# A change to a kernel

A Trainium2 kernel in Tile. Each change is traced through the code before it is run; then its result is given, and at the end why.

## The inputs

From the reference program:

~~~python
D_MODEL = 1024
BATCH = 1
SEQ = 512
DEPTH = 1
HEAD_DIM = 64
NSA_HEADS = 8
NSA_KV = 2
SWA_HEADS = 8
SWA_KV = 1
CMP_STRIDE = 16
CMP_LEN = 2 * CMP_STRIDE
CMP_HIDDEN = 256
SEL_LEN = 64
SEL_TOPN = 16
SEL_LOCAL = 2
NSA_WINDOW = 512
SWA_WINDOW = 128
Q_BLOCK = 128
D_FF = 2816
ROPE_THETA = 10000.0
RMS_EPS = 1e-6
FFN_HALF = 0.5
NEG_INF = -1e30
FORCE = 1e9
NSA_Q_W = NSA_HEADS * HEAD_DIM
NSA_KV_W = NSA_KV * HEAD_DIM
NSA_GATE_W = 3 * NSA_HEADS
SWA_Q_W = SWA_HEADS * HEAD_DIM
SWA_KV_W = SWA_KV * HEAD_DIM
IN_WIDTHS = (NSA_Q_W, NSA_KV_W, NSA_KV_W, NSA_KV_W, NSA_KV_W, NSA_KV_W, NSA_KV_W, NSA_GATE_W,
             SWA_Q_W, SWA_KV_W, SWA_KV_W, D_MODEL, D_MODEL)
kernel_name = 'hybrid_nsa_swa_sink_macaron'
_drawn_inputs = setup_inputs
def setup_inputs(seed: int = 0) -> dict:
    key = jax.random.key(seed)
    ks = jax.random.split(key, 24)
    f32 = jnp.float32
    def w(k, shape, fan_in):
        return jax.random.normal(k, shape, f32) * fan_in ** -0.5
    def gain(k, shape):
        return 1.0 + 0.02 * jax.random.normal(k, shape, f32)
    w_in_width = sum(IN_WIDTHS)
    return {
        'x': jax.random.normal(ks[0], (BATCH, SEQ, D_MODEL), f32),
        'positions': jnp.broadcast_to(jnp.arange(SEQ, dtype=jnp.int32), (BATCH, SEQ)),
        'norm_ffn1': gain(ks[1], (DEPTH, D_MODEL)),
        'ffn1_gate': w(ks[2], (DEPTH, D_MODEL, D_FF), D_MODEL),
        'ffn1_up': w(ks[3], (DEPTH, D_MODEL, D_FF), D_MODEL),
        'ffn1_down': w(ks[4], (DEPTH, D_FF, D_MODEL), D_FF),
        'norm_mix': gain(ks[5], (DEPTH, D_MODEL)),
        'w_in': w(ks[6], (DEPTH, D_MODEL, w_in_width), D_MODEL),
        'cmp_pe_k': 0.1 * jax.random.normal(ks[7], (DEPTH, CMP_LEN, HEAD_DIM), f32),
        'cmp_k_w1': w(ks[8], (DEPTH, CMP_LEN * HEAD_DIM, CMP_HIDDEN), CMP_LEN * HEAD_DIM),
        'cmp_k_w2': w(ks[9], (DEPTH, CMP_HIDDEN, HEAD_DIM), CMP_HIDDEN),
        'cmp_pe_v': 0.1 * jax.random.normal(ks[10], (DEPTH, CMP_LEN, HEAD_DIM), f32),
        'cmp_v_w1': w(ks[11], (DEPTH, CMP_LEN * HEAD_DIM, CMP_HIDDEN), CMP_LEN * HEAD_DIM),
        'cmp_v_w2': w(ks[12], (DEPTH, CMP_HIDDEN, HEAD_DIM), CMP_HIDDEN),
        'swa_sinks': jax.random.normal(ks[13], (DEPTH, SWA_HEADS), f32),
        'w_branch_a': w(ks[14], (DEPTH, NSA_Q_W, D_MODEL), NSA_Q_W),
        'w_branch_b': w(ks[15], (DEPTH, SWA_Q_W, D_MODEL), SWA_Q_W),
        'w_out': w(ks[16], (DEPTH, D_MODEL, D_MODEL), D_MODEL),
        'norm_ffn2': gain(ks[17], (DEPTH, D_MODEL)),
        'ffn2_gate': w(ks[18], (DEPTH, D_MODEL, D_FF), D_MODEL),
        'ffn2_up': w(ks[19], (DEPTH, D_MODEL, D_FF), D_MODEL),
        'ffn2_down': w(ks[20], (DEPTH, D_FF, D_MODEL), D_FF),
        'norm_final': gain(ks[21], (D_MODEL,)),
    }
def setup_inputs(seed=0):
    import zlib
    import numpy as np
    out = dict(_drawn_inputs(seed))
    spreads = {}
    factors = {'norm_ffn1': 6.123,
     'norm_mix': 8.0,
     'cmp_pe_k': 8.0,
     'cmp_pe_v': 21.508,
     'swa_sinks': 64.0,
     'norm_ffn2': 7.318,
     'norm_final': 7.504}
    for name, (base, spread) in spreads.items():
        noise = np.random.default_rng([zlib.crc32(name.encode()), seed]).standard_normal(out[name].shape)
        drawn = base * np.exp(spread * noise) if base else spread * noise
        out[name] = jnp.asarray(drawn.astype(out[name].dtype))
    for name, factor in factors.items():
        out[name] = (out[name] * factor).astype(out[name].dtype)
    return out
~~~

## The kernel

This version passes the check below. Parts that the changes do not touch are left out, as marked.

~~~python
import math
from contextlib import ExitStack
from itertools import chain
import concourse.bass as bass
import concourse.tile as tile
from concourse import mybir
from concourse._compat import with_exitstack
F32 = mybir.dt.float32
F32R = mybir.dt.float32r
I32 = mybir.dt.int32
AF = mybir.ActivationFunctionType
OP = mybir.AluOpType
AX = mybir.AxisListType
S = 512
D = 1024
KD = D // 128
DFF = 2816
NF = DFF // 128
EPS = 1e-6
THIRDS = ((0, 8), (8, 16), (16, 22))
# ... lines 21 to 26 stand in the diff
TWO_PI = 2 * math.pi
MAGIC = 1.5 * 2.0 ** 23
def parts(x):
    out = []
    for _ in range(3):
# ... lines 32 to 39 left out
def f32(ap):
    return ap.bitcast(F32)
class Weights:
    SLOTS = 4
    AHEAD = 2
    RAW = 4
    def __init__(self, tc, ctx):
        self.nc = tc.nc
        self.raw_pool = ctx.enter_context(tc.tile_pool(name="wraw", bufs=self.RAW))
        pool = ctx.enter_context(tc.tile_pool(name="wring", bufs=1))
        self.hi = pool.tile([128, self.SLOTS, 8, 128], F32R, name="whi")
        self.lo = pool.tile([128, self.SLOTS, 8, 128], F32R, name="wlo")
        self.blocks = []
# ... lines 53 to 58 stand in the diff
        while len(self.raw) <= n and len(self.raw) < len(self.blocks):
            ap, nk, ncol = self.blocks[len(self.raw)]
            t = self.raw_pool.tile([128, 8, 128], F32, name="raw")
            self.nc.sync.dma_start(t[:, :nk, :ncol], ap)
            self.raw.append(t)
    def prep(self, n):
        nc = self.nc
        while self.prepped <= n and self.prepped < len(self.blocks):
            i = self.prepped
            self.load(i + self.RAW - 1)
            _, nk, ncol = self.blocks[i]
            src = self.raw[i][:, :nk, :ncol]
# ... lines 71 to 77 stand in the diff
        self.prep(i + self.AHEAD)
        self.pos += 1
        s = i % self.SLOTS
        return self.hi[:, s], self.lo[:, s]
    def next_pair(self):
        i = self.pos
        assert i % 2 == 0
        self.prep(i + 1 + self.AHEAD)
        self.pos += 2
        s = i % self.SLOTS
        return self.hi[:, s:s + 2], self.lo[:, s:s + 2]
def flat(t):
    return t.rearrange("p a b -> p (a b)")
def dram(ap, offset, pattern):
    return bass.AP(tensor=ap.tensor, offset=ap.offset + offset, ap=pattern)
def cols(w, width, r0, nk, c0, n):
    return dram(w, r0 * width + c0, [[width, 128], [128 * width, nk], [1, n]])
# ... lines 95 to 98 left out
    def add(self, *gens):
        self.queue.extend(gens)
# ... lines 101 to 110 left out
    def until(self, n):
        while len(self.queue) > n:
            for _ in self.queue.pop(0):
                pass
@with_exitstack
def layer(ctx, tc, a, out, dbg=None):
    nc = tc.nc
    tensor, scalar, vector, gpsimd = nc.tensor, nc.scalar, nc.vector, nc.gpsimd
    const = ctx.enter_context(tc.tile_pool(name="const", bufs=1))
    main = ctx.enter_context(tc.tile_pool(name="main", bufs=1))
    psum = ctx.enter_context(tc.tile_pool(name="psum", bufs=2, space=bass.MemoryType.PSUM))
    W = Weights(tc, ctx)
# ... lines 123 to 132 stand in the diff
        tensor.matmul(out, lhsT, rhs, start=start, stop=stop)
# ... lines 134 to 142 stand in the diff
                W.plan(cols(a[f"ffn{n}_down"], D, f0 * 128, f1 - f0, d * 128, 128), f1 - f0)
    def plan_in(c0, n):
# ... lines 145 to 151 stand in the diff
    for n in ("cmp_k_w1", "cmp_v_w1"):
# ... lines 153 to 160 stand in the diff
        W.plan(cols(a["w_branch_a"], D, 0, 4, d * 128, 128), 4)
    for d in range(KD):
        plan_in(C_GA + d * 128, 128)
        plan_in(C_GB + d * 128, 128)
# ... lines 165 to 169 left out
    uh = main.tile([128, KD, S], F32R, name="uh")
    ul = main.tile([128, KD, S], F32R, name="ul")
    G = main.tile([128, 16, S], F32R, name="G")
# ... lines 173 to 178 stand in the diff
    vector.memset(mhalf, -0.5)
    gpsimd.affine_select(ident, ones, pattern=[[-1, 128]], compare_op=OP.is_equal, fill=0.0, base=0,
                         channel_multiplier=1)
# ... lines 182 to 187 left out
    tkc = const.tile([128, 4, 64], F32, name="tkc")
    tks = const.tile([128, 4, 64], F32, name="tks")
# ... lines 190 to 192 left out
    sink = const.tile([128, 2, 8], F32, name="sink")
    mask_n = const.tile([128, 512], F32, name="mask_n")
    mask_s = const.tile([128, 256], F32, name="mask_s")
    mask_c = const.tile([128, 4, 32], F32, name="mask_c")
    seen = const.tile([128, 1], F32, name="seen")
    fold = const.tile([128, 192], F32, name="fold")
    s2, fold_e, fold_o = fold[:, 64:128], fold[:, 64:192], fold[:, 0:128]
    def build_masks():
# ... lines 201 to 208 left out
        gpsimd.memset(mask_c, 0.0)
        gpsimd.affine_select(mask_c, mask_c, pattern=[[128, 4], [-16, 32]], compare_op=OP.is_ge, fill=BIG,
                             base=-31, channel_multiplier=1)
# ... lines 212 to 219 stand in the diff
        pc = p.tile([128, 1], I32, name="pc")
        vector.memset(pc, 0)
# ... lines 222 to 229 left out
        vector.tensor_tensor(ang, p5[:, :, None].to_broadcast([128, 5, 32]),
                             inv[:, None, :].to_broadcast([128, 5, 32]), op=OP.mult)
        def times_rounded(dst, src, by):
            vector.tensor_scalar(dst, src, by, MAGIC, op0=OP.mult, op1=OP.add)
# ... lines 234 to 252 stand in the diff
        vector.tensor_scalar(m, ang, -1.0, None, op0=OP.mult)
        vector.tensor_tensor(m, m, ang, op=OP.max)
        vector.tensor_scalar(m, m, -1.0, HALF_PI, op0=OP.mult, op1=OP.add)
        for c in (0, 32):
            scalar.activation(cos[:, :, c:c + 32], m, AF.Sin)
    def norm_in(d, norm):
        g = gains[:, norm, d:d + 1]
        scalar.activation(uh[:, d], h[:, d], AF.Identity, scale=g)
        vector.scalar_tensor_tensor(ul[:, d], h[:, d], g, f32(uh[:, d]), op0=OP.mult, op1=OP.subtract)
        square(d)
    def square(d):
# ... lines 264 to 270 stand in the diff
        ps = tbank()
        for t in range(4):
            mm(ps[:, 0, t:t + 1], sqacc[:, t * 128:(t + 1) * 128], ones[:, :1], True, True)
# ... lines 274 to 277 left out
        b = temp.tile([128, 4], F32, name="nb", bufs=1)
        vector.tensor_tensor(b, y, y, op=OP.mult)
        vector.tensor_tensor(b, b, v, op=OP.mult)
        vector.tensor_scalar(b, b, -0.5, 1.5, op0=OP.mult, op1=OP.add)
        col = temp.tile([128, 4], F32, name="rcol", bufs=1)
# ... lines 283 to 289 stand in the diff
        for t in range(4):
            mm(ps[:, t], ones, dg[:, t], True, True)
        scalar.copy(r_b, flat(ps))
    def mm3(ps, w, x, n):
        (wh, wl), (xh, xl) = w, x
        for k in range(n):
            mm(ps, wh[:, k], xh(k), k == 0, False)
            mm(ps, wh[:, k], xl(k), False, False)
# ... lines 298 to 323 stand in the diff
                vector.scalar_tensor_tensor(h[:, d], po, 0.5, h[:, d], op0=OP.mult, op1=OP.add)
                if third == 2:
                    after(d)
    with pool("temp1", 2) as temp, pool("start") as start:
# ... lines 328 to 330 left out
        for i, n in enumerate(("norm_ffn1", "norm_mix", "norm_ffn2", "norm_final")):
            nc.scalar.dma_start(rows[8 * i:8 * i + 8], dram(a[n], 0, [[128, 8], [1, 128]]))
# ... lines 333 to 358 stand in the diff
    with ExitStack() as mixing:
        temp = mixing.enter_context(pool("temp2"))
        qk = mixing.enter_context(pool("qk"))
        kv_stack = mixing.enter_context(ExitStack())
        kvp = kv_stack.enter_context(pool("kv"))
        ks_t = qk.tile([128, 2, S], F32R, name="ks_t")
        vs = qk.tile([128, 4, 128], F32R, name="vs")
        kc_t = qk.tile([128, 2, 64], F32R, name="kc_t")
        vc = qk.tile([32, 2, 128], F32R, name="vc")
        gate = qk.tile([128, 4, 24], F32, name="gate")
        nrow = qk.tile([128, 4], F32, name="nrow")
# ... lines 370 to 393 stand in the diff
                    for x in ("turn_a", "turn_b"))
            c = tc_[:, t0:t0 + nt, None, :].to_broadcast([128, nt, nh, 64])
            vector.tensor_tensor(o, src, c, op=OP.mult)
            for x, y in ((0, 32), (32, 0)):
                sn = ts_[:, t0:t0 + nt, None, x:x + 32].to_broadcast([128, nt, nh, 32])
                vector.tensor_tensor(b[..., x:x + 32], src[..., y:y + 32], sn, op=OP.mult)
            gpsimd.tensor_tensor(o, o, b, op=OP.add)
            return o
        def split_v(dst, src, t):
            scalar.activation(dst[..., 0:64], src, AF.Identity, scale=col[:, t:t + 1])
            vector.scalar_tensor_tensor(dst[..., 64:128], src, col[:, t:t + 1], f32(dst[..., 0:64]),
                                        op0=OP.mult, op1=OP.subtract)
        def twice(dst_h, dst_l, src, n):
            b = src[:, :, None, :].to_broadcast([src.shape[0], n, 2, 64])
            dh = dst_h.rearrange("p n (two d) -> p n two d", two=2)
            dl = dst_l.rearrange("p n (two d) -> p n two d", two=2)
            scalar.copy(dh, b)
            vector.tensor_tensor(dl, b, f32(dh), op=OP.subtract)
        def heads(ps, n=64):
            return ps.rearrange("p t (a d) -> p t a d", d=n)
        later = []
        def kv_done(ty, kd):
            def done(t0, ps):
                p = heads(ps)
                kk = rope(p[:, :, 0:2], t0, 2, 2, tkc, tks)
                for t in range(2):
                    twice(kd[:, t0 + t, :, 0], kd[:, t0 + t, :, 1], kk[:, t], 2)
                    split_v(v[:, ty, t0 + t], p[:, t, 2:4], t0 + t)
                if t0 == 2:
                    later.append(k_turn(ty, kd))
            return done
# ... lines 425 to 434 stand in the diff
                qq = rope(heads(ps), t0, 2, 4, tqc, tqs)
                ql = temp.tile([128, 2, 4, 128], F32R, name="ql")
                split(ql[..., 0:64], ql[..., 64:128], qq)
                later.append(q_turn(slot0 + t0, ql))
# ... lines 439 to 468 stand in the diff
                    pass
        def with_later(g):
            todo, later[:] = list(later), []
            for n, us in enumerate(g):
                yield us
                if n >= 2:
                    while todo:
                        try:
                            yield next(todo[0])
                            break
                        except StopIteration:
                            todo.pop(0)
            for x in todo:
                yield from x
        def compress_in(ix, kcv, blk):
            full = cmp_p.tile([128, 16, 64], F32, name="blk_f")
            vector.memset(full[:, :, 31:64:32], 0.0)
            for g in range(2):
                ps = tbank()
# ... lines 488 to 534 left out
                    kb = cmp_p.tile([64, 64], F32, name="kb")
# ... lines 536 to 553 left out
        with pool("cmp", side="right") as cmp_p:
            kcv = cmp_p.tile([128, 4, 4, 128], F32, name="kcv")
            kd0 = G[:, 4:8].rearrange("p t (g n c) -> p t g n c", g=2, n=2)
            blk = [G[:, i:i + 4].rearrange("p n (j c) -> p (n j) c", c=128) for i in (8, 12)]
            def kcv_done(t0, ps):
                for t in range(2):
                    p = heads(ps)[:, t]
                    scalar.activation(kcv[:, t0 + t].rearrange("p a (two d) -> p a two d", two=2),
                                      p[:, :, None, :].to_broadcast([128, 4, 2, 64]), AF.Identity,
# ... lines 563 to 569 stand in the diff
            next(g)
            norm_rows(col)
            vector.tensor_scalar(nrow, col, -1.0, None, op0=OP.mult)
            rb = col[:, :, None].to_broadcast([128, 4, 64])
            for t_k, t_q, base in ((tkc, tqc, cos), (tks, tqs, sin)):
# ... lines 575 to 661 stand in the diff
            for i in range(4):
# ... lines 663 to 689 stand in the diff
                u.least = lambda hd, h0=u.h0: sink[:, 1, h0 + hd:h0 + hd + 1]
# ... lines 691 to 763 stand in the diff
            def ml(k):
                return pts[:, k] if k < 4 else more[:, k - 4]
            for d in range(KD):
# ... lines 767 to 781 left out
            for d in range(KD):
                ps = acc(False)
                mm3(ps, W.next(), m_in, KD)
                vector.tensor_tensor(h[:, d], ps, h[:, d], op=OP.add)
# ... lines 786 to 800 stand in the diff
                scalar.activation(o_t[:, t], o_t[:, t], AF.Identity, scale=col[:, t:t + 1])
            else:
                vector.tensor_scalar(o_t[:, t], o_t[:, t], col[:, t:t + 1], None, op0=OP.mult)
# ... lines 804 to 824 left out
~~~

## The check

Each version is built for the chip and then run in the instruction-level simulator with its race detector on. The run must end, and the outputs must be finite and agree with the reference within bounds. A version can fail by a data race, a semaphore race, a deadlock, NaN or inf, wrong values, a read of memory that it has not written, or a refusal by the build. The simulator fills memory that was never written with NaN and refuses most reads of bytes that still belong to an earlier tile. Tile gives a tile its slot at its first write; tiles of one tag take their slots in the order in which the code first writes them, while other ready work may be reordered; a deadlock over slots is found when the kernel is built.

## Change 1, to the kernel above

~~~diff
--- before.py
+++ after.py
@@ -21,6 +21,7 @@
 WIN = 3992
 C_Q, C_KC, C_SLC, C_WIN, C_GATE, C_SQ, C_SK, C_GA, C_GB = 0, 512, 768, 1024, 1280, 1304, 1816, 1944, 2968
 BIG = 1e30
+FILL = 0.6
 TOP = 3e38
 PI = 3.1415925
 HALF_PI = math.pi / 2
@@ -53,6 +54,7 @@
         self.raw = []
         self.prepped = 0
         self.pos = 0
+        self.low = tc.nc.vector
     def plan(self, ap, nk, nc=128):
         self.blocks.append((ap, nk, nc))
     def load(self, n):
@@ -71,7 +73,7 @@
             hi = self.hi[:, i % self.SLOTS, :nk, :ncol]
             lo = self.lo[:, i % self.SLOTS, :nk, :ncol]
             nc.scalar.copy(hi, src)
-            nc.vector.tensor_tensor(lo, src, f32(hi), op=OP.subtract)
+            self.low.tensor_tensor(lo, src, f32(hi), op=OP.subtract)
             self.prepped += 1
     def next(self):
         i = self.pos
@@ -123,10 +125,10 @@
     ctx.enter_context(tc.manual_schedule())
     turn = [0]
     def acc(filler=True):
-        turn[0] ^= 1
-        return psum.tile([128, 512], F32, name="acc" if filler or turn[0] else "o")
-    def tbank():
-        return psum.tile([128, 4, 128], F32, name="tp")
+        turn[0] += 1
+        return psum.tile([128, 512], F32, name="acc" if filler else ("acc", "o", "s")[turn[0] % 3])
+    def tbank(dtype=F32):
+        return psum.tile([128, 4, 128], dtype, name="tp")
     def pool(name, bufs=1, side="left"):
         return tc.tile_pool(name=name, bufs=bufs, side=side, reuse_waits="tile")
     def mm(out, lhsT, rhs, start, stop):
@@ -134,9 +136,9 @@
     def split(hi, lo, src):
         scalar.copy(hi, src)
         vector.tensor_tensor(lo, src, f32(hi), op=OP.subtract)
-    def plan_ffn(n):
+    def plan_ffn(n, begun=0):
         for f0, f1 in THIRDS:
-            for f in range(f0, f1):
+            for f in range(max(f0, begun), f1):
                 for w in ("gate", "up"):
                     W.plan(cols(a[f"ffn{n}_{w}"], DFF, 0, KD, f * 128, 128), KD)
             for d in range(KD):
@@ -145,7 +147,7 @@
         for c in range(c0, c0 + n, 128):
             m = min(128, c0 + n - c)
             W.plan(cols(a["w_in"], WIN, 0, KD, c, m), KD, m)
-    plan_ffn(1)
+    plan_ffn(1, 2)
     plan_in(C_KC, 256)
     plan_in(C_SLC, 256)
     plan_in(C_WIN, 256)
@@ -153,8 +155,8 @@
         for r in range(2):
             for c in range(2):
                 W.plan(cols(a[n], 256, r * 1024, 8, c * 128, 128), 8)
-    plan_in(C_GATE, 24)
     plan_in(C_SK, 128)
+    plan_in(C_GATE, 128)
     plan_in(C_Q, 512)
     plan_in(C_SQ, 512)
     for d in range(KD):
@@ -173,6 +175,7 @@
     sqacc = main.tile([128, S], F32, name="sqacc")
     r_b = main.tile([128, S], F32, name="r_b")
     ident = const.tile([128, 128], F32, name="ident")
+    ident_r = const.tile([128, 128], F32R, name="ident_r")
     ones = const.tile([128, 128], F32, name="ones")
     mhalf = const.tile([128, 4], F32, name="mhalf")
     vector.memset(ones, 1.0)
@@ -212,8 +215,6 @@
         gpsimd.affine_select(seen, ones[:, :1], pattern=[[0, 1]], compare_op=OP.is_ge, fill=0.0, base=-31,
                              channel_multiplier=1)
         gpsimd.memset(fold, 0.0)
-        vector.tensor_copy(fold[0:64, 64:128], ident[0:64, 0:64])
-        vector.tensor_copy(fold[64:128, 64:128], ident[64:128, 64:128])
     def rope_tables(p):
         inv = p.tile([128, 32], F32, name="inv")
         nc.scalar.dma_start(inv, dram(a["inv_freq"], 0, [[0, 128], [1, 32]]))
@@ -234,19 +235,24 @@
             vector.tensor_scalar(dst, dst, MAGIC, None, op0=OP.subtract)
         def less(dst, f, part, src):
             vector.scalar_tensor_tensor(dst, f, -part, src, op0=OP.mult, op1=OP.add)
+        yield
         times_rounded(n, ang, 1.0 / 65536)
         less(ang, n, 65536.0, ang)
         times_rounded(k, ang, 1.0 / TWO_PI)
         times_rounded(q, n, WRAP / TWO_PI)
+        yield
         for part in TWO_PI_PARTS:
             less(ang, k, part, ang)
+        yield
         for part, c in zip(TWO_PI_PARTS, WRAP_PARTS):
             vector.tensor_scalar(m, n, c, None, op0=OP.mult)
             less(m, q, part, m)
             vector.tensor_tensor(ang, ang, m, op=OP.add)
+            yield
         times_rounded(w, ang, 1.0 / TWO_PI)
         for part in TWO_PI_PARTS:
             less(ang, w, part, ang)
+        yield
         vector.tensor_scalar(ang, ang, PI, -PI, op0=OP.min, op1=OP.max)
         scalar.activation(sin[:, :, 0:32], ang, AF.Sin, scale=-1.0)
         scalar.activation(sin[:, :, 32:64], ang, AF.Sin)
@@ -264,7 +270,7 @@
         if d == 0:
             gpsimd.tensor_tensor(sqacc, h[:, d], h[:, d], op=OP.mult)
         else:
-            sq = temp.tile([128, S], F32, name="sq", bufs=1)
+            sq = temp.tile([128, S], F32, name="turn_a", bufs=1)
             gpsimd.tensor_tensor(sq, h[:, d], h[:, d], op=OP.mult)
             gpsimd.tensor_tensor(sqacc, sqacc, sq, op=OP.add)
     def norm_col():
@@ -283,7 +289,7 @@
         vector.tensor_tensor(col, y, b, op=OP.mult)
         return col
     def norm_rows(col):
-        dg = temp.tile([128, S], F32, name="sq", bufs=1).rearrange("p (t c) -> p t c", t=4)
+        dg = sqacc.rearrange("p (t c) -> p t c", t=4)
         for t in range(4):
             vector.tensor_scalar(dg[:, t], ident, col[:, t:t + 1], None, op0=OP.mult)
         ps = tbank()
@@ -298,26 +304,32 @@
             mm(ps, wl[:, k], xh(k), False, k == n - 1)
     u_in = (lambda k: uh[:, k]), (lambda k: ul[:, k])
     g_in = (lambda k: G[:, k]), (lambda k: G[:, 8 + k])
-    def ffn(after):
+    def swiglu(pg, pu, j):
+        z = temp.tile([128, S], F32, name="z")
+        vector.tensor_tensor(z, pg, r_b, op=OP.mult)
+        s = temp.tile([128, S], F32, name="s")
+        scalar.activation(s, z, AF.Silu)
+        t = temp.tile([128, S], F32, name="t")
+        vector.tensor_tensor(t, pu, r_b, op=OP.mult)
+        g = temp.tile([128, S], F32, name="g")
+        vector.tensor_tensor(g, s, t, op=OP.mult)
+        split(G[:, j], G[:, 8 + j], g)
+    def ffn(after, begun=(), side=None):
         for third, (f0, f1) in enumerate(THIRDS):
-            for f in range(f0, f1):
+            for f in range(f0 + (len(begun) if f0 == 0 else 0), f1):
                 pg = acc(False)
                 mm3(pg, W.next(), u_in, KD)
-                if f == 0:
+                if f == len(begun):
                     col = norm_col()
                 pu = acc(False)
                 mm3(pu, W.next(), u_in, KD)
-                if f == 0:
+                if f == len(begun):
                     norm_rows(col)
-                z = temp.tile([128, S], F32, name="z")
-                vector.tensor_tensor(z, pg, r_b, op=OP.mult)
-                s = temp.tile([128, S], F32, name="s")
-                scalar.activation(s, z, AF.Silu)
-                t = temp.tile([128, S], F32, name="t")
-                vector.tensor_tensor(t, pu, r_b, op=OP.mult)
-                g = temp.tile([128, S], F32, name="g")
-                vector.tensor_tensor(g, s, t, op=OP.mult)
-                split(G[:, f - f0], G[:, 8 + f - f0], g)
+                    for j, b in enumerate(begun):
+                        swiglu(*b, j)
+                swiglu(pg, pu, f - f0)
+                if side is not None:
+                    next(side, None)
             for d in range(KD):
                 po = acc(False)
                 mm3(po, W.next(), g_in, f1 - f0)
@@ -333,26 +345,60 @@
         for i, n in enumerate(("cmp_pe_k", "cmp_pe_v")):
             nc.scalar.dma_start(rows[32 + 16 * i:48 + 16 * i], dram(a[n], 0, [[128, 16], [1, 128]]))
         nc.scalar.dma_start(posi[64:68], dram(a["positions"], 0, [[128, 4], [1, 128]]))
+        w_in0 = start.tile([128, KD, 2, 256], F32, name="w_in0")
         for c in range(4):
             nc.sync.dma_start(x[:, :, c * 256:(c + 1) * 256],
                               dram(a["x"], c * 256, [[D, 128], [128 * D, 4], [1, 256]]))
+            for i, n in enumerate(("ffn1_gate", "ffn1_up")):
+                nc.sync.dma_start(w_in0[:, 2 * c:2 * c + 2, i], cols(a[n], DFF, c * 256, 2, 0, 256))
         for i, n in enumerate(("cmp_k_w2", "cmp_v_w2")):
             nc.scalar.dma_start(w2[:, i], dram(a[n], 0, [[64, 128], [128 * 64, 2], [1, 64]]))
         nc.scalar.dma_start(sink[:, 0], dram(a["swa_sinks"], 0, [[0, 128], [1, 8]]))
         vector.tensor_copy(rows[64:68], posi[64:68])
+        vector.tensor_copy(ident_r, ident)
         ps = tbank()
         tensor.transpose(ps[:, 0, :68], rows[:68], ident[:68, :68])
         vector.tensor_copy(cols_c, ps[:, 0, :68])
-        vector.tensor_scalar(sink[:, 1], sink[:, 0], -1.0, None, op0=OP.mult)
-        for d in range(KD):
+        begun = [[acc(False) for _ in range(2)] for _ in range(2)]
+        def x_in(d):
             ps = tbank()
             for t in range(4):
                 tensor.transpose(ps[:, t], x[:, t, d * 128:(d + 1) * 128], ident)
             vector.tensor_copy(h[:, d], flat(ps))
             norm_in(d, 0)
-        build_masks()
-        rope_tables(start)
-        ffn(lambda d: norm_in(d, 1))
+            src = w_in0[:, d].rearrange("p m (f c) -> p f m c", f=2)
+            hi, lo = (w[:, :, d].rearrange("p (f m) c -> p f m c", f=2) for w in (W.hi, W.lo))
+            scalar.copy(hi, src)
+            vector.tensor_tensor(lo, src, f32(hi), op=OP.subtract)
+        def begin(f, m, k):
+            s = 2 * f + m
+            mm(begun[f][m], W.hi[:, s, k], uh[:, k], k == 0, False)
+            mm(begun[f][m], W.hi[:, s, k], ul[:, k], False, False)
+            mm(begun[f][m], W.lo[:, s, k], uh[:, k], False, k == KD - 1)
+        x_in(0)
+        for d in range(KD):
+            if d + 1 < KD:
+                x_in(d + 1)
+            if d < KD - 2:
+                for f in range(2):
+                    for m in range(2):
+                        begin(f, m, d)
+        W.load(2)
+        for f in range(2):
+            for m in range(2):
+                for d in (KD - 2, KD - 1):
+                    begin(f, m, d)
+        def side_work():
+            for _ in range(2):
+                yield
+            build_masks()
+            yield
+            vector.tensor_scalar(sink[:, 1], sink[:, 0], -1.0, None, op0=OP.mult)
+            vector.tensor_copy(fold[0:64, 64:128], ident[0:64, 0:64])
+            vector.tensor_copy(fold[64:128, 64:128], ident[64:128, 64:128])
+            yield
+            yield from rope_tables(start)
+        ffn(lambda d: norm_in(d, 1), begun, side_work())
     if dbg == 1:
         nc.sync.dma_start(out, h)
         return
@@ -370,24 +416,19 @@
         k_t = kvp.tile([128, 2, 2, 2, S], F32R, name="k_t")
         v = kvp.tile([128, 2, 4, 2, 128], F32R, name="v")
         col = None
-        def project(n, done):
-            pair = n == 256
-            hi, lo = W.next_pair() if pair else W.next()
-            for t0 in range(0, 4, 2 if pair else 4):
-                ps = acc()
-                view = ps.rearrange("p (t c) -> p t c", c=256 if pair else 128)
-                for t in range(t0, t0 + (2 if pair else 4)):
-                    o = view[:, t - t0, :n]
-                    ts = slice(t * 128, t * 128 + 128)
+        def project(done):
+            hi, lo = W.next_pair()
+            for t0 in (0, 2):
+                ps = acc().rearrange("p (t c) -> p t c", t=2)
+                for t in range(2):
+                    ts = slice((t0 + t) * 128, (t0 + t) * 128 + 128)
                     for k in range(KD):
-                        wh = hi[:, :, k] if pair else hi[:, k, :n]
-                        wl = lo[:, :, k] if pair else lo[:, k, :n]
-                        mm(o, uh[:, k, ts], wh, k == 0, False)
-                        mm(o, uh[:, k, ts], wl, False, False)
-                        mm(o, ul[:, k, ts], wh, False, k == KD - 1)
+                        mm(ps[:, t], uh[:, k, ts], hi[:, :, k], k == 0, False)
+                        mm(ps[:, t], uh[:, k, ts], lo[:, :, k], False, False)
+                        mm(ps[:, t], ul[:, k, ts], hi[:, :, k], False, k == KD - 1)
                         if k % 2:
-                            yield 6 * max(n, 64) / 2400
-                done(t0, view)
+                            yield 0.65
+                done(t0, ps)
         def rope(src, t0, nt, nh, tc_, ts_):
             n = nt * nh * 64
             o, b = (temp.tile([128, S], F32, name=x)[:, :n].rearrange("p (t a d) -> p t a d", t=nt, a=nh)
@@ -425,10 +466,10 @@
         def k_turn(ty, kd):
             for g in range(2):
                 for part in range(2):
-                    ps = tbank()
+                    ps = tbank(F32R)
                     for t in range(4):
-                        tensor.transpose(ps[:, t], f32(kd[:, t, g, part]), ident)
-                    (scalar.copy if part else vector.tensor_copy)(k_t[:, ty, g, part], flat(ps))
+                        tensor.transpose(ps[:, t], kd[:, t, g, part], ident_r)
+                    (scalar.copy if part else vector.tensor_copy)(k_t[:, ty, g, part], f32(flat(ps)))
                     yield 0.25
         def q_done(slot0):
             def done(t0, ps):
@@ -439,30 +480,30 @@
             return done
         def q_turn(slot, ql):
             for t in range(2):
-                ps = tbank()
+                ps = tbank(F32R)
                 for hd in range(4):
-                    tensor.transpose(ps[:, hd], f32(ql[:, t, hd]), ident)
-                scalar.copy(G[:, slot + t], flat(ps))
+                    tensor.transpose(ps[:, hd], ql[:, t, hd], ident_r)
+                scalar.copy(G[:, slot + t], f32(flat(ps)))
                 yield 0.25
-        def skv_done(t0, ps):
-            kk = rope(ps[:, :, None, 0:64], 0, 4, 1, tkc, tks)
-            kd = G[:, 2:4].rearrange("p n (t c) -> p n t c", t=4)
-            twice(kd[:, 0], kd[:, 1], kk[:, :, 0], 4)
-            for t in range(4):
-                split_v(vs[:, t:t + 1], ps[:, t:t + 1, 64:128], t)
-            def turn():
-                for part in range(2):
-                    p = tbank()
-                    for t in range(4):
-                        tensor.transpose(p[:, t], f32(kd[:, part, t]), ident)
-                    (scalar.copy if part else vector.tensor_copy)(ks_t[:, part], flat(p))
-                    yield 0.25
-            later.append(turn())
-        def gate_done(t0, ps):
-            for t in range(4):
-                scalar.activation(gate[:, t], ps[:, t, 0:24], AF.Exp, scale=nrow[:, t:t + 1])
-            vector.tensor_scalar(gate, gate, 1.0, None, op0=OP.add)
-            vector.reciprocal(gate, gate)
+        sk_dup = G[:, 2:4].rearrange("p n (t c) -> p n t c", t=4)
+        def skv_gate_done(t0, ps):
+            ts = slice(t0, t0 + 2)
+            kk = rope(ps[:, :, None, 0:64], t0, 2, 1, tkc, tks)
+            twice(sk_dup[:, 0, ts], sk_dup[:, 1, ts], kk[:, :, 0], 2)
+            for t in range(2):
+                split_v(vs[:, t0 + t:t0 + t + 1], ps[:, t:t + 1, 64:128], t0 + t)
+                scalar.activation(gate[:, t0 + t], ps[:, t, 128:152], AF.Exp, scale=nrow[:, t0 + t:t0 + t + 1])
+            if t0 == 2:
+                vector.tensor_scalar(gate, gate, 1.0, None, op0=OP.add)
+                vector.reciprocal(gate, gate)
+                later.append(sk_turn())
+        def sk_turn():
+            for part in range(2):
+                p = tbank(F32R)
+                for t in range(4):
+                    tensor.transpose(p[:, t], sk_dup[:, part, t], ident_r)
+                (scalar.copy if part else vector.tensor_copy)(ks_t[:, part], f32(flat(p)))
+                yield 0.25
         def run(*gens):
             for g in gens:
                 for _ in g:
@@ -563,7 +604,7 @@
                                       scale=col[:, t0 + t:t0 + t + 1])
                 if t0 == 2:
                     later.extend((compress_in(0, kcv, blk[0]), compress_in(1, kcv, blk[1])))
-            g = project(256, kcv_done)
+            g = project(kcv_done)
             for _ in range(3):
                 next(g)
             col = norm_col()
@@ -575,87 +616,25 @@
                 vector.tensor_tensor(t_k, base[:, :4], rb, op=OP.mult)
                 vector.tensor_scalar(t_q, t_k, -0.125, None, op0=OP.mult)
             run(g)
-            run(with_later(project(256, kv_done(0, kd0))))
-            run(with_later(project(256, kv_done(1, kd0))))
+            run(with_later(project(kv_done(0, kd0))))
+            run(with_later(project(kv_done(1, kd0))))
             run(with_later(compress(0, blk[0])))
             run(with_later(compress(1, blk[1])))
-            run(with_later(project(24, gate_done)))
-            run(with_later(project(128, skv_done)))
-            run(with_later(project(256, q_done(0))))
+            run(with_later(project(skv_gate_done)))
+            run(with_later(project(q_done(0))))
             run(*later)
             later.clear()
-        fill = Filler()
         def filler(g):
             yield from g
             while later:
                 yield from later.pop(0)
-        fill.add(filler(project(256, q_done(4))), filler(project(256, q_done(8))))
         att_stack = mixing.enter_context(ExitStack())
         att = att_stack.enter_context(pool("att", side="right"))
+        pt_bufs = [(G[:, 12], G[:, 13]), (G[:, 14], G[:, 15])]
         pt_turn = [0]
-        pt_bufs = [[(G[:, 12], G[:, 13]), (G[:, 14], G[:, 15])]]
         class Unit:
-            pass
-        def unit_scores(u, hd):
-            q = G[:, u.slot, hd * 128:hd * 128 + 128]
-            ps = psum.tile([128, 512], F32, name="s")
-            for part in range(2):
-                mm(ps[:, :u.n], q, u.k(part), part == 0, part == 1)
-            vector.tensor_tensor_reduce(ps[:, :u.n], ps[:, :u.n], u.mask, 1.0, u.least(hd), OP.add, OP.min,
-                                        u.m[:, hd:hd + 1])
-            scalar.activation(u.p[:, hd, :u.n], ps[:, :u.n], AF.Exp, bias=u.m[:, hd:hd + 1], scale=-1.0,
-                              accum_out=u.sum[:, hd:hd + 1])
-        def cmp_scores(u):
-            ps = psum.tile([128, 512], F32, name="s")
-            view = ps[:, :128].rearrange("p (a c) -> p a c", a=4)
-            for hd in range(4):
-                for part in range(2):
-                    mm(view[:, hd], G[:, u.slot, hd * 128:hd * 128 + 128], u.k(part), part == 0, part == 1)
-            sm = att.tile([128, 4, 32], F32, name="sm")
-            vector.tensor_tensor(sm, view, mask_c[:, u.i, None, :].to_broadcast([128, 4, 32]), op=OP.add)
-            vector.tensor_reduce(u.m, sm, AX.X, OP.min)
-            for hd in range(4):
-                scalar.activation(u.p[:, hd], sm[:, hd], AF.Exp, bias=u.m[:, hd:hd + 1], scale=-1.0,
-                                  accum_out=u.sum[:, hd:hd + 1])
-        def unit_weights(u):
-            c = att.tile([128, 4], F32, name="c", bufs=2)
-            if u.ty == "s":
-                e = att.tile([128, 4], F32, name="e")
-                vector.tensor_tensor(e, u.m, sink[:, 0, u.h0:u.h0 + 4], op=OP.add)
-                scalar.activation(e, e, AF.Exp)
-                vector.tensor_tensor(u.sum, u.sum, e, op=OP.add)
-            vector.reciprocal(c, u.sum)
-            if u.ty != "s":
-                vector.tensor_tensor(c, c, u.gate, op=OP.mult)
-            if u.ty == 2:
-                if u.i == 0:
-                    vector.tensor_scalar(c, c, seen, None, op0=OP.mult)
-                vector.tensor_tensor(u.p, u.p, c[:, :, None].to_broadcast([128, 4, 32]), op=OP.mult)
-            else:
-                for hd in range(4):
-                    gpsimd.tensor_scalar(u.p[:, hd, :u.n], u.p[:, hd, :u.n], c[:, hd:hd + 1], 1.0, op0=OP.mult,
-                                         op1=OP.mult)
-        def unit_turn(u, kb):
-            n = 32 if u.ty == 2 else 128
-            ps = tbank()
-            for hd in range(4):
-                tensor.transpose(ps[:n, hd], u.p[:, hd, kb * n:kb * n + n], ident)
-            pt_turn[0] ^= 1
-            ph, pl = pt_bufs[0][pt_turn[0]]
-            split(ph[:n], pl[:n], flat(ps)[:n])
-            return ph[:n], pl[:n]
-        def unit_values(u, kb, p):
-            first, last = kb == 0 and u.first, kb == u.nb - 1 and u.last
-            mm(u.o.ps, u.v(kb), p[0], first, False)
-            mm(u.o.ps, u.v(kb), p[1], False, last)
-        def output(u):
-            xs = att.tile([128, 2, 2, 128], F32, name="xs")
-            scalar.copy(xs.rearrange("p a b c -> p (a b c)"), u.o.ps)
-            ps = tbank()
-            mm(ps[:, 0:2], fold_e, xs[:, :, 0], True, False)
-            mm(ps[:, 0:2], fold_o, xs[:, :, 1], False, True)
-            o = flat(ps)[:, 0:256]
-            split(G[:, u.slot, 0:256], G[:, u.slot, 256:512], o)
+            begun = scored = ready = False
+            turned = 0
         class Out:
             ps = None
         def nsa_units(g):
@@ -663,27 +642,27 @@
                 o = Out()
                 for ty in (0, 1, 2):
                     u = Unit()
-                    u.ty, u.i, u.slot, u.o = ty, i, 4 * g + i, o
+                    u.ty, u.i, u.slot, u.o, u.after = ty, i, 4 * g + i, o, None
                     u.first, u.last = ty == 0, ty == 2
+                    branch = (1, 2, 0)[ty]
+                    u.gate = gate[:, i, branch * 8 + g * 4:branch * 8 + g * 4 + 4]
                     if ty == 2:
                         u.n, u.nb = 32, 1
-                        u.k = lambda part: kc_t[:, part, g * 32:g * 32 + 32]
-                        u.v = lambda kb: vc[:, g]
+                        u.k = lambda part, g=g: kc_t[:, part, g * 32:g * 32 + 32]
+                        u.v = lambda kb, g=g: vc[:, g]
                     else:
                         u.n, u.nb = 128 * (i + 1), i + 1
                         u.mask = mask_n[:, 384 - 128 * i:]
                         u.least = lambda hd: TOP
-                        u.k = lambda part, ty=ty, n=u.n: k_t[:, ty, g, part, :n]
-                        u.v = lambda kb, ty=ty: v[:, ty, kb, g]
-                    branch = (1, 2, 0)[ty]
-                    u.gate = gate[:, i, branch * 8 + g * 4:branch * 8 + g * 4 + 4]
+                        u.k = lambda part, ty=ty, g=g, n=u.n: k_t[:, ty, g, part, :n]
+                        u.v = lambda kb, ty=ty, g=g: v[:, ty, kb, g]
                     yield u
         def swa_units(half):
             for i in range(4):
                 u = Unit()
-                u.ty, u.i, u.slot, u.o, u.h0 = "s", i, 8 + 4 * half + i, Out(), 4 * half
+                k0 = max(i - 1, 0)
+                u.ty, u.i, u.slot, u.o, u.h0, u.after = 3, i, 8 + 4 * half + i, Out(), 4 * half, None
                 u.first = u.last = True
-                k0 = max(i - 1, 0)
                 u.nb = i + 1 - k0
                 u.n = 128 * u.nb
                 u.mask = mask_s[:, 256 - u.n:]
@@ -691,73 +670,159 @@
                 u.k = lambda part, k0=k0, n=u.n: ks_t[:, part, k0 * 128:k0 * 128 + n]
                 u.v = lambda kb, k0=k0: vs[:, k0 + kb]
                 yield u
+        def scores(u, hs):
+            ps = psum.tile([128, 512], F32, name="s")
+            view = ps.rearrange("p (a c) -> p a c", c=u.n) if u.n in (128, 256) else ps[:, None, :u.n]
+            if u.ty == 2:
+                view = ps[:, :128].rearrange("p (a c) -> p a c", c=32)
+            for j, hd in enumerate(hs):
+                for part in range(2):
+                    mm(view[:, j], G[:, u.slot, hd * 128:hd * 128 + 128], u.k(part), part == 0, part == 1)
+            return view
+        def score_least(u, hs, view):
+            if u.ty == 2:
+                sm = att.tile([128, 4, 32], F32, name="sm")
+                vector.tensor_tensor(sm, view, mask_c[:, u.i, None, :].to_broadcast([128, 4, 32]), op=OP.add)
+                vector.tensor_reduce(u.m, sm, AX.X, OP.min)
+                return sm
+            for j, hd in enumerate(hs):
+                vector.tensor_tensor_reduce(view[:, j], view[:, j], u.mask, 1.0, u.least(hd), OP.add, OP.min,
+                                            u.m[:, hd:hd + 1])
+            return view
+        def score_exp(u, hs, view):
+            for j, hd in enumerate(hs):
+                scalar.activation(u.p[:, hd, :u.n], view[:, j], AF.Exp, bias=u.m[:, hd:hd + 1], scale=-1.0,
+                                  accum_out=u.sum[:, hd:hd + 1])
+            if u.ty == 3:
+                h0 = slice(hs[0], hs[-1] + 1)
+                scalar.activation(u.e[:, h0], u.e[:, h0], AF.Exp)
+        def score_scale(u, hs):
+            h0 = slice(hs[0], hs[-1] + 1)
+            if u.ty == 3:
+                vector.tensor_tensor(u.sum[:, h0], u.sum[:, h0], u.e[:, h0], op=OP.add)
+            vector.reciprocal(u.c[:, h0], u.sum[:, h0])
+            if u.ty < 3:
+                vector.tensor_tensor(u.c[:, h0], u.c[:, h0], u.gate[:, h0], op=OP.mult)
+            if u.ty == 2:
+                if u.i == 0:
+                    vector.tensor_scalar(u.c, u.c, seen, None, op0=OP.mult)
+                vector.tensor_tensor(u.p, u.p, u.c[:, :, None].to_broadcast([128, 4, 32]), op=OP.mult)
+                return
+            for hd in hs:
+                gpsimd.tensor_scalar(u.p[:, hd, :u.n], u.p[:, hd, :u.n], u.c[:, hd:hd + 1], 1.0, op0=OP.mult,
+                                     op1=OP.mult)
+        def output(u):
+            up = att.tile([64, 2, 2, 128], F32, name="up")
+            o = att.tile([128, 2, 128], F32, name="osum")
+            x = u.o.ps.rearrange("p (a b c) -> p a b c", a=2, b=2)
+            scalar.copy(up.rearrange("p a b c -> p (a b c)"), u.o.ps[64:128])
+            for odd in range(2):
+                vector.tensor_tensor(o[odd * 64:odd * 64 + 64], x[0:64, :, odd], up[:, :, odd], op=OP.add)
+            split(G[:, u.slot, 0:256], G[:, u.slot, 256:512], flat(o))
+            if u.after is not None:
+                u.after()
         def attend(units, us):
-            cur = None
-            for nxt in chain(units, (None,)):
-                if nxt is not None:
-                    nxt.m = att.tile([128, 4], F32, name="m4", bufs=2)
-                    nxt.sum = att.tile([128, 4], F32, name="sum4", bufs=2)
-                    if nxt.ty == 2:
-                        nxt.p = att.tile([128, 4, 32], F32, name="pc")
-                    else:
-                        nxt.p = att.tile([128, 4, S], F32, name="p", bufs=2)
-                if cur is not None and cur.first:
-                    cur.o.ps = psum.tile([128, 512], F32, name="o")
-                steps = max(0 if nxt is None else 1 if nxt.ty == 2 else 4, 0 if cur is None else cur.nb)
-                turned = None
-                for st in range(steps + 1):
-                    if nxt is not None:
-                        if nxt.ty == 2:
-                            if st == 0:
-                                cmp_scores(nxt)
-                        elif st < 4:
-                            unit_scores(nxt, st)
-                    done = turned
-                    turned = None
-                    if cur is not None and st < cur.nb:
-                        turned = unit_turn(cur, st)
-                    if done is not None:
-                        unit_values(cur, st - 1, done)
-                    fill(us)
-                if nxt is not None:
-                    unit_weights(nxt)
-                if cur is not None and cur.last:
-                    output(cur)
-                cur = nxt
-        def nsa_all():
-            yield from nsa_units(0)
-            fill.until(1)
-            yield from nsa_units(1)
-        attend(nsa_all(), 0.5)
-        fill.until(0)
-        kv_stack.close()
-        abp = mixing.enter_context(pool("branch"))
-        am = abp.tile([128, KD, S], F32, name="am")
-        pts = abp.tile([128, 4, S], F32R, name="pts")
-        pt_bufs[0] = [(pts[:, 0], pts[:, 1]), (pts[:, 2], pts[:, 3])]
+            units = list(units)
+            s_ops = []
+            for n, u in enumerate(units):
+                per = 4 if u.n <= 128 else 2 if u.n <= 256 else 1
+                s_ops += [(n, list(range(x, x + per))) for x in range(0, 4, per)]
+            t_ops = [(n, kb) for n, u in enumerate(units) for kb in range(u.nb)]
+            exps, lows, values = [], [], []
+            while s_ops or t_ops or exps or lows or values:
+                now_values, values = values, []
+                for u, kb, p in now_values:
+                    if kb == 0 and u.first:
+                        u.o.ps = psum.tile([128, 512], F32, name="o")
+                    mm(u.o.ps, u.v(kb), p[0], kb == 0 and u.first, False)
+                    mm(u.o.ps, u.v(kb), p[1], False, kb == u.nb - 1 and u.last)
+                now_lows, lows = lows, []
+                for u, kb, ps, ph, pl in now_lows:
+                    vector.tensor_tensor(pl, ps, f32(ph), op=OP.subtract)
+                    values.append((u, kb, (ph, pl)))
+                now_exps, exps = exps, []
+                for x in now_exps:
+                    score_exp(*x)
+                fill(us)
+                turn = None
+                if t_ops and units[t_ops[0][0]].ready:
+                    n, kb = t_ops.pop(0)
+                    u = units[n]
+                    w = 32 if u.ty == 2 else 128
+                    ps = tbank()
+                    for hd in range(4):
+                        tensor.transpose(ps[:w, hd], u.p[:, hd, kb * w:kb * w + w], ident)
+                    turn = u, kb, flat(ps)[:w], w
+                score = None
+                if s_ops and (s_ops[0][0] < 2 or not t_ops or s_ops[0][0] <= t_ops[0][0] + 1):
+                    n, hs = s_ops.pop(0)
+                    u = units[n]
+                    if hs[0] == 0:
+                        if u.before is not None:
+                            u.before()
+                        u.m, u.sum, u.c, u.e = (att.tile([128, 4], F32, name=x, bufs=2) for x in ("m", "sum", "c", "e"))
+                        u.p = (att.tile([128, 4, 32], F32, name="pc") if u.ty == 2 else
+                               att.tile([128, 4, S], F32, name="p", bufs=2))
+                    score = u, hs, scores(u, hs)
+                if turn is not None:
+                    u, kb, ps, w = turn
+                    pt_turn[0] ^= 1
+                    ph, pl = (b[:w] for b in pt_bufs[pt_turn[0]])
+                    scalar.copy(ph, ps)
+                    lows.append((u, kb, ps, ph, pl))
+                if score is not None:
+                    u, hs, view = score
+                    view = score_least(u, hs, view)
+                    if u.ty == 3:
+                        h0 = slice(hs[0], hs[-1] + 1)
+                        vector.tensor_tensor(u.e[:, h0], u.m[:, h0],
+                                             sink[:, 0, u.h0 + hs[0]:u.h0 + hs[-1] + 1], op=OP.add)
+                    exps.append((u, hs, view))
+                for u, hs, _ in now_exps:
+                    score_scale(u, hs)
+                    u.ready = u.ready or hs[-1] == 3
+                for u, kb, _ in now_values:
+                    if kb == u.nb - 1 and u.last:
+                        output(u)
+        W.low = gpsimd
+        fill = Filler()
+        fill.add(filler(project(q_done(4))), filler(project(q_done(8))))
+        branch_pool = []
+        def nsa_done():
+            kv_stack.close()
+            abp = mixing.enter_context(pool("branch"))
+            am = abp.tile([128, KD, S], F32, name="am")
+            pts = abp.tile([128, 4, S], F32R, name="pts")
+            pt_bufs[:] = [(pts[:, 0], pts[:, 1]), (pts[:, 2], pts[:, 3])]
+            branch_pool.extend((am, pts))
+            fill.add(filler(project(q_done(12))), branch_a(am))
         def view(slot0, part):
             return lambda k: G[:, slot0 + 4 * (k // 2):slot0 + 4 * (k // 2) + 4,
                                part * 256 + k % 2 * 128:part * 256 + k % 2 * 128 + 128]
         a_in, b_in = (view(0, 0), view(0, 1)), (view(8, 0), view(8, 1))
-        def branch_a():
+        def branch_a(am):
             for d in range(KD):
-                w = W.next()
                 ps = acc()
                 o = ps.rearrange("p (t c) -> p t c", t=4)
-                (wh, wl), (xh, xl) = w, a_in
+                (wh, wl), (xh, xl) = W.next(), a_in
                 for k in range(4):
                     mm(o, wh[:, k], xh(k), k == 0, False)
                     mm(o, wh[:, k], xl(k), False, False)
                     mm(o, wl[:, k], xh(k), False, k == 3)
-                    yield 0.64
+                    yield 0.65
                 scalar.copy(am[:, d], ps)
-        def swa_all():
-            yield from swa_units(0)
-            fill.until(1)
-            yield from swa_units(1)
-        fill.add(filler(project(256, q_done(12))), branch_a())
-        attend(swa_all(), 0.5)
+        units = [[*nsa_units(0)], [*nsa_units(1)], [*swa_units(0)], [*swa_units(1)]]
+        for g in units:
+            for u in g:
+                u.before = None
+        units[1][0].before = lambda: fill.until(1)
+        units[2][0].before = lambda: fill.until(0)
+        units[3][0].before = lambda: fill.until(1)
+        units[1][-1].after = nsa_done
+        attend([u for g in units for u in g], FILL)
         fill.until(0)
+        W.low = vector
+        am, pts = branch_pool
         att_stack.close()
         with pool("merge", 2, side="right") as mp:
             more = mp.tile([128, 4, S], F32R, name="more", bufs=1)
@@ -786,15 +851,22 @@
                 norm_in(d, 2)
     with pool("temp3", 2) as temp, pool("end") as end:
         o_t = end.tile([128, 4, D], F32, name="o_t")
+        scaled = []
+        def turn_out():
+            d, hg = scaled.pop(0)
+            ps = tbank()
+            for t in range(4):
+                tensor.transpose(ps[:, t], hg[:, t * 128:(t + 1) * 128], ident)
+            scalar.copy(o_t[:, :, d * 128:(d + 1) * 128], ps)
         def last(d):
             square(d)
             hg = temp.tile([128, S], F32, name="hg")
             scalar.activation(hg, h[:, d], AF.Identity, scale=gains[:, 3, d:d + 1])
-            ps = tbank()
-            for t in range(4):
-                tensor.transpose(ps[:, t], hg[:, t * 128:(t + 1) * 128], ident)
-            scalar.copy(o_t[:, :, d * 128:(d + 1) * 128], ps)
+            scaled.append((d, hg))
+            if d:
+                turn_out()
         ffn(last)
+        turn_out()
         col = norm_col()
         for t in range(4):
             if t % 2:
~~~

### Trace

1. The hunks, in order.
 - `FILL` and `W.low`: the engine for the low weight half, first vector, later gpsimd.
 - `acc`, `tbank`: plain `acc(False)` rotates tags acc/o/s; `tp` may be F32R.
 - `plan_ffn(1, 2)`: drops four weight blocks. SK is planned before a 128-wide GATE.
 - `ident_r`, fold copies moved, `rope_tables` yields, `sq` becomes `turn_a`, and `dg` lives in `sqacc`.
 - `swiglu`, `ffn(begun, side)`, and `w_in0` with an early start in four PSUM tiles.
 - `project` in pairs only, F32R transposes, `skv_gate_done`.
 - `attend` rewritten as a pipeline; `output` without matmul; `nsa_done` swaps pools midway.
 - The end: `turn_out` one step late.

2. PSUM tags: do the four early tiles fit? `turn[0]` runs 1..4, giving o, s, acc, o. With acc, o, s, tp at two slots each, that is 8 banks. In `ffn`, `pg` is turn 5 (s, second slot) and `pu` is turn 6 (acc, second slot). Turn 7 wants o, freed by `swiglu(*b, j)`, emitted before it. `norm_col` and `norm_rows` use `tp` only. The four groups sit in separate banks, so one start cannot clear another's bits, as the Trainium skill's PSUM page has it for a bank.

3. Early weights. `cols(a[n], DFF, c * 256, 2, 0, 256)` fills `w_in0[:, 2c:2c+2, i]`, shape [128, 2, 256]; c=0..3 covers all eight k. `"p m (f c) -> p f m c"` against `W.hi[:, :, d]` split `(f m)` puts gate 0, up 0, gate 1, up 1 in slots 0..3, and `begin` uses `s = 2 * f + m`. For d=0: `x_in(1)`, then begin with k=0, start true. For d=5: `x_in(6)`, begin 5. d=6 runs `x_in(7)` without begin; the last loop does 6 and 7, stop at 7. Every k appears once, after its write. `prep(0)` then rewrites slot 0 with the next block, following those reads in code order, so the tracked dependency holds it.

4. Planned order. FFN1 now has 68-4=64 blocks; with KC, SLC, WIN 70, eight cmp blocks 78, SK and GATE 80, Q at 80, SQ at 84. All pairs start even, so `assert i % 2 == 0` holds. GATE reads columns 1280..1407 of 3992; only `128:152` is used, with SK at `0:128`. In bounds and matching.

5. Is `sqacc` overwritten too soon as `dg`? `norm_col` reads it with four matmuls, then `dg` is written, then read; the next `square(0)` comes later in code. Each `norm_col` is emitted before its `norm_rows`, and the final `norm_col` follows eight fresh squares.

6. Side work. `next(side, None)` is called for f=2..21: 20 times. Yields: 2+1+1, then in `rope_tables` three, one per wrap part (`parts` makes four), one: 12. So the tables finish inside `start`, before the first `tkc` use. `fold` is zeroed in `build_masks` before its copies.

7. F32R transposes: `ps` is F32R, the same dtype as `kd`, `ql` or `sk_dup`, with `ident_r` F32R. The skill says transposes write the input dtype uncast; the values were already rounded to F32R. Readers use `f32(flat(ps))`. `sk_dup` occupies G 2..3; `q_turn` for slots 2, 3 runs only at `run(*later)`, after `with_later` has drained `sk_turn`.

8. `attend` by hand. Unit 0 (n=128): iteration 1 scores heads 0..3, iteration 2 exps and scales, `ready`; iteration 3 turns, 4 writes low, 5 does values. `p` has two buffers: unit 3 scores only when the turn head is at least 2, so units 0 and 1 are fully transposed. `pc`: unit 5 needs head 4, past unit 2. `m`, `sum`, `c` follow the same distance. `s`: exps of one step are emitted before the next step's scores. The transposed buffers alternate; a turn at i+2 follows the values of i at the head of that iteration. `e` stays unwritten for ty<3 and unread there.

9. Middle unit, n=384: `per` is 1, view `ps[:, None, :384]`, `view[:, 0]`. For n=256, two heads of 256 fill 512. Last `swa` unit: `e` is added per head slice before its exp, and its sum after. Correct.

10. `output`: `up` copies partitions 64..127 to 0..63, then adds `x[0:64, :, odd]` (PSUM) to SBUF, writing partitions 0 or 64. One PSUM input only; the result equals the old fold of even into 0..63 and odd into 64..127.

11. The swap in `nsa_done`. Let T be the last NSA turn; values and `output` come at T+2. The turn at T+1 used one pair of G 12..15; its values come at T+3. Could `q_done(12)` overwrite them first? Unit 28 may be scored only with head 27, which needs turns of units 24 to 26 (five turns), hence T+5 at the earliest, when `fill.until(1)` forces it. All old buffers are consumed. `k_t` and `v` have no later reader at the close.

12. A remaining slot question: at T+5 the turn of unit 26 holds one `tp` bank while `fill.until(1)` emits several `q_turn` banks before `scalar.copy(ph, ps)`. Strict alternation of slots would deadlock, since scalar's copy stands behind. Slots come from a free pool at first write, so the other bank, already read by its own copy, is available each time. This is the riskiest point. `until(1)` on unit 12 and `until(0)` on unit 24 probably find their work already done at 0.6 per step.

13. `W.low = gpsimd` touches SBUF operands only, so GpSimd's bar on PSUM does not stand in its way. Space: mixing gains about 1 KiB in `att` plus 0.5 KiB for `ident_r`, and loses the 2 KiB `sq`. The start phase gains 16 KiB for `w_in0`; its full sum depends on left-out lines, but that phase lacks `kv`, `qk` and `att`.

14. `turn_out`: d=1 pops 0, ..., d=7 pops 6, the final call pops 7; `hg` has two buffers. The copies precede the final scaling.

15. Weighing: no fault is found. The riskiest new access is the held `tp` bank of step 12, closed by allocation from free slots at first write in `tbank`; the forecast is a pass, with a slot deadlock as the main alternative.

Verdict before the run: it passes the check (chance of passing: 75 in 100).

### Result

The version deadlocked.

~~~text
DeadlockException: Deadlock detected!
Tile raw_5526 (needed by I-5527, InstDMACopy from kernel.py::64) is waiting for a slot of tag 'raw' (without tag= or offset=, a tile's tag is its name) of pool 'wraw' (bufs=4); all of that tag's slots are held by raw_4054, raw_5129, raw_5133, raw_5406.
Tile tp_5347 (needed by I-5348, InstMatmult from kernel.py::485) is waiting for a slot of tag 'tp' (without tag= or offset=, a tile's tag is its name) of pool 'psum' (bufs=2); all of that tag's slots are held by tp_5245, tp_5341.
Tile ql_5338 (needed by I-5339, InstTensorCopy from kernel.py::137) is waiting for a slot of tag 'ql' (without tag= or offset=, a tile's tag is its name) of pool 'temp2' (bufs=1); all of that tag's slots are held by ql_5280.
If the tiles on a line above must be live at the same time, raise bufs= for their tag or give some of them another tag.
  line 893, in kernel: with tile.TileContext(nc) as tc:
~~~

## Trying a fix

Line 485 is the transpose in `q_turn`; line 137 is `scalar.copy` in `split`. At unit 28 `attend` takes tp_5245 and emits its transposes, then `u.before()` runs `fill.until(1)` before either reader of that bank is emitted. Inside it, ScalarE waits to write ql_5338 until both `q_turn` banks have read ql_5280. tp_5341 serves the first; its `scalar.copy` stands behind ql_5338's. tp_5347 serves the second and finds both slots held. raw_5526 is a consequence: the copies freeing raw buffers also queue on ScalarE. The new call between `tbank()` and its readers set this off; step 12 overlooked `ql`'s single slot. The hook must run while no turn bank is held. Moving only `scalar.copy(ph, ps)` would not suffice, as the subtraction in `lows` also reads the bank.

~~~diff
--- before.py
+++ after.py
@@ -747,5 +747,13 @@
                 turn = None
                 if t_ops and units[t_ops[0][0]].ready:
-                    n, kb = t_ops.pop(0)
+                    turn = t_ops.pop(0)
+                score = None
+                if s_ops and (s_ops[0][0] < 2 or not t_ops or s_ops[0][0] <= t_ops[0][0] + 1):
+                    score = s_ops.pop(0)
+                    u = units[score[0]]
+                    if score[1][0] == 0 and u.before is not None:
+                        u.before()
+                if turn is not None:
+                    n, kb = turn
                     u = units[n]
                     w = 32 if u.ty == 2 else 128
@@ -754,11 +762,8 @@
                         tensor.transpose(ps[:w, hd], u.p[:, hd, kb * w:kb * w + w], ident)
                     turn = u, kb, flat(ps)[:w], w
-                score = None
-                if s_ops and (s_ops[0][0] < 2 or not t_ops or s_ops[0][0] <= t_ops[0][0] + 1):
-                    n, hs = s_ops.pop(0)
+                if score is not None:
+                    n, hs = score
                     u = units[n]
                     if hs[0] == 0:
-                        if u.before is not None:
-                            u.before()
                         u.m, u.sum, u.c, u.e = (att.tile([128, 4], F32, name=x, bufs=2) for x in ("m", "sum", "c", "e"))
                         u.p = (att.tile([128, 4, 32], F32, name="pc") if u.ty == 2 else
~~~

The pops and the score condition stay as they were, but the hook now precedes the turn's `tbank()`. All earlier `tp` readers are already emitted, so both `q_turn` banks can read ql_5280 and release it for ql_5338. No space or slot count changes. The main risks are a fault hidden later in the sliding-window or merge phase, and `fill(us)` stopping between the two banks of a `q_turn`. The filler budget is unchanged, and the earlier projections got past that point. Chance of passing: 83 in 100.

The patched version passed the check.

The run confirms that the deadlock is gone under the check; it was not run on a chip. The patch cures the fault and keeps the pipeline, but gives up having the turn's transposes ahead of the forced drain. Unit 28 is inferred, and where a call of `fill(us)` stops rests on the left-out lines of `Filler`. `filler` still transposes each first `ql` late: a pause between its two passes could meet the same circle, so that order merits mending.

## Why change 1 failed

A slot returns only after its tile's last access, and on an engine whose order is kept that access cannot pass an earlier instruction that is itself waiting. The message names the held slots and the waiting tiles; the order between them is read from the code, with `manual_schedule` evidently keeping the scalar order. The passing kernel had the same one-slot `ql`, but called `fill.until` between units, with `unit_turn`'s reads already emitted.

On a chip. The build stops while the instructions are being ordered, so no program exists and nothing reaches a chip.

The trace in hindsight. Step 12 reached the place and closed it falsely: "the other bank, already read by its own copy, is available each time". It checked only the `tp` tag and never asked whether that copy could run. `name="ql"` in `pool("temp2")`, whose default is `bufs=1`, and `filler`, which drains `later` only after `yield from g`, were both printed. Writing out the scalar queue during `fill.until(1)` would have shown the split of the second `ql`, then the copy of the first pass, and only then `scalar.copy(ph, ps)`.

Step 11's bound of T+5 at the earliest holds, but unit 25 is ready to turn only at T+3 and unit 26 at T+5, so the forced call falls at T+6, and the T+5 of step 12 is one step early. Step 11 tested only buffer overwriting. Step 15 rested the pass on step 12's claim. The patched version leaves the `ql` order alone and removes the held bank.

To carry over. When other work comes to be emitted between a tile's write and its last read, count the free slots of that tag. Then follow every tile inside that work whose tag can run out of slots, asking whether the instructions that free slots are queued behind a write that waits for one.
